# A change to a kernel

A Trainium2 kernel in raw Bass. Each change is traced through the code before it is run; then its result is given, and at the end why.

## The inputs

From the reference program:

~~~python
D_MODEL = 1024
BATCH = 1
SEQ = 512
DEPTH = 2
N_MIXERS = 2
N_GDN_LAYERS = (DEPTH + 1) // 2
N_DIFF_LAYERS = DEPTH // 2
GDN_HEADS = 8
GDN_DK = 128
GDN_DV = 128
GDN_QK = GDN_HEADS * GDN_DK
GDN_V = GDN_HEADS * GDN_DV
GDN_CONV = 4
GDN_CHUNK = 64
GDN_IN = 2 * GDN_QK + 2 * GDN_V + 2 * GDN_HEADS
DIFF_HEADS = 8
DIFF_HD = D_MODEL // (2 * DIFF_HEADS)
DIFF_IN = 3 * D_MODEL
DIFF_Q_BLOCK = 128
ROPE_THETA = 10000.0
FFN_HIDDEN = 2816
FFN_CONV = 3
DEEPNORM_ALPHA = (2.0 * DEPTH) ** 0.25
DEEPNORM_BETA = (8.0 * DEPTH) ** -0.25
LN_EPS = 1e-5
RMS_EPS = 1e-6
kernel_name = "hybrid_gdn_diffattn_convffn_deepnorm"
_drawn_inputs = setup_inputs
def setup_inputs(seed: int = 0) -> dict:
    key = jax.random.key(seed)
    ks = jax.random.split(key, 24)
    f32 = jnp.float32
    nrm = lambda k, shape, s: jax.random.normal(k, shape, f32) * s
    x = jax.random.normal(ks[0], (BATCH, SEQ, D_MODEL), f32)
    offset = jax.random.randint(ks[1], (BATCH, 1), 0, 4096, dtype=jnp.int32)
    positions = offset + jnp.arange(SEQ, dtype=jnp.int32)[None, :]
    ng, nd = N_GDN_LAYERS, N_DIFF_LAYERS
    conv_ch = 2 * GDN_QK + GDN_V
    dt = jnp.exp(jax.random.uniform(ks[2], (ng, GDN_HEADS), f32, math.log(1e-3), math.log(1e-1)))
    return {
        "x": x,
        "positions": positions,
        "gdn_w_in": nrm(ks[3], (ng, D_MODEL, GDN_IN), D_MODEL ** -0.5),
        "gdn_conv_w": nrm(ks[4], (ng, GDN_CONV, conv_ch), GDN_CONV ** -0.5),
        "gdn_a_log": jnp.log(jax.random.uniform(ks[5], (ng, GDN_HEADS), f32, 1.0, 16.0)),
        "gdn_dt_bias": dt + jnp.log(-jnp.expm1(-dt)),
        "gdn_norm_w": 1.0 + nrm(ks[6], (ng, GDN_DV), 0.02),
        "gdn_w_out": nrm(ks[7], (ng, GDN_V, D_MODEL), GDN_V ** -0.5 * DEEPNORM_BETA),
        "diff_w_in": nrm(ks[8], (nd, D_MODEL, DIFF_IN), D_MODEL ** -0.5),
        "diff_lam_q1": nrm(ks[9], (nd, DIFF_HD), 0.1),
        "diff_lam_k1": nrm(ks[10], (nd, DIFF_HD), 0.1),
        "diff_lam_q2": nrm(ks[11], (nd, DIFF_HD), 0.1),
        "diff_lam_k2": nrm(ks[12], (nd, DIFF_HD), 0.1),
        "diff_subln_w": 1.0 + nrm(ks[13], (nd, 2 * DIFF_HD), 0.02),
        "diff_w_out": nrm(ks[14], (nd, D_MODEL, D_MODEL), D_MODEL ** -0.5 * DEEPNORM_BETA),
        "ffn_w_up": nrm(ks[15], (DEPTH, D_MODEL, 2 * FFN_HIDDEN), D_MODEL ** -0.5),
        "ffn_conv_w": nrm(ks[16], (DEPTH, FFN_CONV, 2 * FFN_HIDDEN), FFN_CONV ** -0.5),
        "ffn_conv_b": nrm(ks[17], (DEPTH, 2 * FFN_HIDDEN), 0.01),
        "ffn_w_down": nrm(ks[18], (DEPTH, FFN_HIDDEN, D_MODEL), FFN_HIDDEN ** -0.5 * DEEPNORM_BETA),
        "ln_mix_g": 1.0 + nrm(ks[19], (DEPTH, D_MODEL), 0.02),
        "ln_mix_b": nrm(ks[20], (DEPTH, D_MODEL), 0.01),
        "ln_ffn_g": 1.0 + nrm(ks[21], (DEPTH, D_MODEL), 0.02),
        "ln_ffn_b": nrm(ks[22], (DEPTH, D_MODEL), 0.01),
    }
def setup_inputs(seed=0):
    import zlib
    import numpy as np
    out = dict(_drawn_inputs(seed))
    spreads = {}
    factors = {'gdn_norm_w': 24.165,
     'diff_lam_q1': 34.724,
     'diff_lam_k1': 50.096,
     'diff_lam_k2': 33.04,
     'diff_subln_w': 24.876,
     'ffn_conv_b': 8.0,
     'ln_mix_b': 3.1,
     'ln_ffn_b': 3.054,
     'diff_lam_q2': 8.0}
    for name, (base, spread) in spreads.items():
        noise = np.random.default_rng([zlib.crc32(name.encode()), seed]).standard_normal(out[name].shape)
        drawn = base * np.exp(spread * noise) if base else spread * noise
        out[name] = __import__('jax').numpy.asarray(drawn.astype(out[name].dtype))
    for name, factor in factors.items():
        out[name] = (out[name] * factor).astype(out[name].dtype)
    return out
~~~

## The kernel

This version passes the check below. Parts that the changes do not touch are left out, as marked.

~~~python
from contextlib import ExitStack
import math
import numpy as np
import concourse.bass as bass
from concourse import mybir
F32 = mybir.dt.float32
F32R = mybir.dt.float32r
I32 = mybir.dt.int32
ALU = mybir.AluOpType
ACT = mybir.ActivationFunctionType
AX = mybir.AxisListType
ds = bass.ds
P = 128
T = 512
NT = T // P
D = 1024
KT = D // P
HEADS = 8
PAIRS = HEADS // 2
HD = 64
FFN = 2816
JT = FFN // P
DEPTH = 2
ALPHA = (2.0 * DEPTH) ** 0.25
# ... lines 25 to 31 left out
RAW = 4
LEVELS = [2, 4, 8, 16, 32, 64]
GDN_AHEAD = HEADS - 1
ATT_AHEAD = HEADS - 2
DOWN_PARTS = [(0, 8), (8, 8), (16, 6)]
C_GDN_IN = 0
C_GDN_OUT = C_GDN_IN + 4 * HEADS
# ... lines 39 to 55 left out
BOTH = (0, 1)
def numbered(keys):
    return {k: i + 1 for i, k in enumerate(keys)}, len(keys)
# ... lines 59 to 78 left out
def build(nc, a):
    ctx = ExitStack()
    with ctx:
# ... lines 82 to 85 left out
        xT = sb("xT", [P, KT, T])
# ... lines 87 to 99 left out
        ident = sb("ident", [P, P])
        upto = sb("upto", [P, P])
        after = sb("after", [P, P])
# ... lines 103 to 110 left out
        gdec = sb("gdec", [P, NT, HEADS])
# ... lines 112 to 114 left out
        heads_row = sb("heads_row", [P, 2, HEADS])
        small = sb("small", [P, 16])
        eps = sb("eps", [P, 3])
        lamv = sb("lamv", [P, 4, HD])
# ... lines 119 to 126 left out
        x_in = place("uh0", 0, "x_in", [P, NT, D])
        rows = place("uh", 0, "rows", [P, 5, P])
        w_ab = place("uh", 2, "w_ab", [P, KT, 2 * HEADS])
        pos_i = place("uh", 3, "pos_i", [P, T], I32)
# ... lines 131 to 133 left out
        inv_f = place("uh", 7, "inv_f", [P, 1])
# ... lines 135 to 138 left out
        qT, kT, vT, gT = ([place("y", 4 * e + i, f"{n}T{e}", [P, T]) for e in BOTH] for i, n in enumerate("qkvg"))
# ... lines 140 to 144 left out
        GL, GU, MB, ER, DT, DD, LT, TM, TT, RW, RV, QD = (pair(n, i) for i, n in enumerate(
            ["GL", "GU", "MB", "ER", "DT", "DD", "LT", "TM", "TT", "RW", "RV", "QD"]))
        PB, WN, KD, AT, LM = GL, GU, MB, DT, DD
        S_V = pair("SV", 12, (P, 2, P))
        v_tok = place("y", 0, "v_tok", [P, NT, D])
# ... lines 150 to 163 left out
        bank = [ctx.enter_context(nc.psum_tensor(f"bank{i}", [P, T], F32)) for i in range(8)]
# ... lines 165 to 167 left out
        hi_ready, lo_ready, chunk_done = sem("hi_ready"), sem("lo_ready"), sem("chunk_done")
        bank_read = [sem("bank_read0"), sem("bank_read1")]
        x_loaded, params_loaded, stored = sem("x_loaded"), sem("params_loaded"), sem("stored")
        masks_ready, eps_ready = sem("masks_ready"), sem("eps_ready")
        turned, turned_out = sem("turned"), sem("turned_out")
        x_split = sem("x_split")
        x_hi_ready = sem("x_hi_ready")
        vec_turned, vec_ready = sem("vec_turned"), sem("vec_ready")
        ab_psum, ab_dve, ab_act = sem("ab_psum"), sem("ab_dve"), sem("ab_act")
# ... lines 177 to 187 left out
        def wait_read(eng, r, half_t):
            eng.wait_ge(bank_read[r % 2], half_t + 2)
# ... lines 190 to 206 left out
        w_gdn = a["gdn_w_in"][0]
# ... lines 208 to 210 left out
        def split_hi(act, base, it, r):
            act.wait_ge(raw_loaded[r % RAW], 16 * (base // RAW + it + r // RAW + 1))
            if not (isinstance(it, int) and base + RAW * it + r < 2):
                act.wait_ge(chunk_done, base + RAW * it + r - 1)
            nc.scalar.activation(w_hi[:, r % 2, :], raw[:, r % RAW, :], ACT.Copy).then_inc(hi_ready, 1)
        def split_lo(dve, base, it, r):
            dve.wait_ge(hi_ready, base + RAW * it + r + 1)
            nc.vector.tensor_tensor(w_lo[:, r % 2, :], raw[:, r % RAW, :], w_hi[:, r % 2, :].bitcast(F32),
                                    ALU.subtract).then_inc(lo_ready, 1)
        def products(out, r, k0, n, total, rhs_hi, rhs_lo):
# ... lines 221 to 227 left out
            last.then_inc(chunk_done, 1)
        block = ctx.enter_context(nc.Block())
        @block.sync
        def _(sp):
            def load(base, it, r, src, first=False):
                if not first:
                    sp.wait_ge(lo_ready, base + RAW * it + r - 3)
                nk, nn = src.shape[1], src.shape[2]
                dst = raw[:, r % RAW, 0:nk * nn].rearrange("p (k n) -> p k n", k=nk)
                sp.dma_start(dst, src).then_inc(raw_loaded[r % RAW], 16)
            def load_gdn(it, r, first=False):
                tile = ORDER[r % RAW] * HEADS + r // RAW
                load(C_GDN_IN, 2 * it, r, tile_of(w_gdn, (2 * it + tile) * P), first)
# ... lines 241 to 254 left out
            for i in range(NT):
                sp.dma_start(x_in[:, i, :], a["x"][0, i * P:(i + 1) * P, :]).then_inc(x_loaded, 16)
# ... lines 257 to 264 left out
            with sp.Fori(0, 2) as it:
                for r in range(4):
                    load(C_V, it, r, w_att[r * 2 * P:(r + 1) * 2 * P, ds(2 * D + it * T, T)]
                         .rearrange("(k p) n -> p k n", p=P))
            with sp.Fori(0, PAIRS) as it:
                for r in range(4):
                    load(C_QK, it, r, tile_of(w_att, (r % 2) * D + (2 * it + r // 2) * P))
            load_out(C_ATT_OUT, a["diff_w_out"][0])
            load_up(1)
            load_down(1)
            out_t = yT[:, :, :].rearrange("p k t -> p (k t)").rearrange("p (i d) -> p i d", i=NT)
            for i in range(NT):
                sp.wait_ge(turned_out, 2 * (i + 1))
                sp.dma_start(a["out"][0, i * P:(i + 1) * P, :], out_t[:, i, :]).then_inc(stored, 16)
# ... lines 279 to 308 stand in the diff
                ins.then_inc(masks_ready, 1)
                pool.wait_ge(masks_ready, m[0])
            def select(view, op, fill, base, pattern, cm):
                made(nc.gpsimd.affine_select(out=view, in_=view, compare_op=op, fill=fill, base=base,
                                             pattern=pattern, channel_multiplier=cm))
            made(nc.gpsimd.memset(ident[:, :], 0.0))
            select(ident[:, :], ALU.not_equal, 1.0, 0, [[-1, P]], 1)
            made(nc.gpsimd.memset(ones[:, :], 1.0))
            made(nc.gpsimd.memset(upto[:, :], 1.0))
            select(upto[:, :], ALU.is_ge, 0.0, 0, [[1, P]], -1)
            made(nc.gpsimd.memset(after[:, :], 1.0))
            select(after[:, :], ALU.is_gt, 0.0, 0, [[-1, P]], 1)
            made(nc.gpsimd.memset(mean_d[:, :], 1.0 / D))
            made(nc.gpsimd.memset(mean_h[:, :], 1.0 / P))
            made(nc.gpsimd.memset(level[:, :, :], 0.0))
            for i, s in enumerate([1] + LEVELS):
# ... lines 325 to 337 left out
            assert m[0] == N_MASKS
# ... lines 339 to 342 left out
            pool.wait_ge(ab_dve, AB_DVE)
            pool.wait_ge(x_split, KT)
            pool.wait_ge(vec_ready, 5)
# ... lines 346 to 348 left out
            with pool.Fori(0, PAIRS) as it:
                for e in BOTH:
# ... lines 351 to 354 left out
                    nc.gpsimd.tensor_tensor(GU[e][:, :, :], rep(upto[:, :]), bc(gdec, h), ALU.mult).then_inc(d_pool, 1)
                    nc.gpsimd.tensor_tensor(GL[e][:, :, :], rep(after[:, :]), bc(gdec, h), ALU.mult).then_inc(d_pool, 1)
                    nc.gpsimd.tensor_tensor(MB[e][:, :, :], rep(after[:, :]), bc(beta, h), ALU.mult).then_inc(d_pool, 1)
# ... lines 358 to 362 left out
                    nc.gpsimd.tensor_tensor(DT[e][:, :, :], DT[e][:, :, :], rep(upto[:, :]),
# ... lines 364 to 371 left out
                    nc.gpsimd.tensor_tensor(TT[e][:, :, :], TT[e][:, :, :], rep(ident[:, :]),
# ... lines 373 to 396 left out
            def ln_start(i):
                if i in (0, 2):
                    pool.wait_ge(chunk_done, C_GDN_OUT if i == 0 else C_ATT_OUT)
                else:
                    pool.wait_ge(chunk_done, C_DOWN[i // 2])
# ... lines 402 to 410 left out
                                        ALU.mult).then_inc(rope_pool, 1)
            def take_v(g):
                nc.gpsimd.tensor_copy(vh[:, :, :], v_tok[:, :, ds(g * P, P)]).then_inc(v_head, 1)
            rope_cos(0, 0)
            rope_cos(0, 1)
            take_v(0)
            with pool.Fori(0, HEADS - 1) as h:
                for kind in range(2):
                    rope_cos(h + 1, kind)
                pool.wait_ge(t_pe, 1 + TP_N * h + TP["pv"])
                take_v(h + 1)
            ln_start(2)
# ... lines 423 to 436 stand in the diff
            act.wait_ge(ab_dve, 3)
            nc.scalar.activation(z, z, ACT.Exp, scale=-1.0).then_inc(ab_act, 1)
            nc.scalar.activation(ab[:, 1, :, HEADS:], b_in, ACT.Exp, scale=-1.0).then_inc(ab_act, 1)
            act.wait_ge(ab_act, 1)
            nc.scalar.activation(z, z, ACT.Ln, bias=ones[:, 0:1]).then_inc(ab_act, 1)
            nc.scalar.activation(heads_row[:, 0, :], heads_row[:, 0, :], ACT.Exp).then_inc(ab_act, 1)
            act.wait_ge(ab_psum, 6)
            nc.scalar.activation(bege[:, :, :], bank[2][:, 64:96].rearrange("p (n h) -> p n h", n=NT),
                                 ACT.Exp).then_inc(ab_act, 1)
            nc.scalar.activation(kdecs[:, :, :], bank[2][:, 96:128].rearrange("p (n h) -> p n h", n=NT),
                                 ACT.Exp).then_inc(ab_act, 1)
            act.wait_ge(lam_dve, 2)
            nc.scalar.activation(small[:, 2:4], small[:, 0:2], ACT.Exp).then_inc(lam_act, 1)
            for i, t in enumerate((sin, cos)):
                act.wait_ge(rope_dve, 2 + 8 * (i + 1))
                nc.scalar.activation(t[:, :], t[:, :], ACT.Sin).then_inc(rope_act, 1)
            def tap(h, r):
                act.wait_ge(chunk_done, 4 * h + r + 1)
                act.wait_ge(in_act, 1 + IA_N * h + (IA["q silu"] if r == 3 else 0))
                nc.scalar.activation(scr[:, r % 2, :], bank[r % 2][:, :], ACT.Copy,
                                     scale=gcw(3, (r - 1) * 8 + h)).then_inc(in_act, 1)
            def silu(h, e, r):
                dst = (qT, kT, vT)[r - 1][e]
                wait_read(act, r, 2 * h + r // 2)
                nc.scalar.activation(dst[:, :], scr[:, r % 2, :], ACT.Silu).then_inc(in_act, 1)
                if r < 3:
                    act.wait_ge(in_act, 1 + IA_N * h + IA["qk"[r - 1] + " silu"])
                    nc.scalar.activation(sq_qk[r - 1][:, :], dst[:, :], ACT.Square).then_inc(in_act, 1)
            def norm_ln(h, e, i):
                act.wait_ge(in_sums, 2 * h + i + 1)
                nc.scalar.activation(sq_qk[i][:, :], X(e, i)[:, :], ACT.Ln, bias=bias_rms).then_inc(in_act, 1)
# ... lines 468 to 476 stand in the diff
                def pe(name):
                    act.wait_ge(d_pe, 1 + h * PE_N + PE_AT[name])
                for src, i, dst in (("er", 2, ER), ("d", 0, DD), ("dT", 1, DT)):
                    pe(src)
                    nc.scalar.activation(dst[e][:, :, :], v3(X(e, i)), ACT.Exp).then_inc(d_act, 1)
                silu(h, e, 3)
                pe("lt")
                nc.scalar.activation(LT[e][:, :, :], v3(X(e, 0)), ACT.Copy).then_inc(d_act, 1)
                if more:
                    split_hi(act, C_GDN_IN, h, 6)
                    gate(h + 1, 1 - e)
                    split_hi(act, C_GDN_IN, h, 7)
                    tap(h + 1, 1)
                    silu(h + 1, 1 - e, 1)
                    split_hi(act, C_GDN_IN, h, 8)
                    tap(h + 1, 2)
                pe("v0")
                nc.scalar.activation(S_V[e][:, 1, :], X(e, 1)[:, 0:P], ACT.Copy).then_inc(d_act, 1)
                pe("w")
                nc.scalar.activation(WN[e][:, :, :], v3(X(e, 0)), ACT.Copy, scale=-1.0).then_inc(d_act, 1)
                if more:
                    silu(h + 1, 1 - e, 2)
                for n in range(1, NT):
                    pe(f"v{n}")
                    nc.scalar.activation(S_V[e][:, 1, :], X(e, 1)[:, n * P:(n + 1) * P], ACT.Copy).then_inc(d_act, 1)
                    if more and n < 3:
                        norm_ln(h + 1, 1 - e, n - 1)
                pe("o")
                nc.scalar.activation(PB[e][:, :, :].rearrange("p n t -> p (n t)"), X(e, 2)[:, :],
                                     ACT.Square).then_inc(d_act, 1)
                if more:
                    split_hi(act, C_GDN_IN, h, 9)
                    tap(h + 1, 3)
                rms = LT[e][:, :, :].rearrange("p n t -> p (n t)")
                pe("ms")
                nc.scalar.activation(rms, X(e, 0)[:, :], ACT.Ln, bias=bias_rms).then_inc(d_act, 1)
                if more:
                    norm_exp(h + 1, 0)
# ... lines 515 to 522 stand in the diff
            split_hi(act, C_GDN_IN, 0, 4)
            tap(0, 2)
            silu(0, 0, 2)
            norm_ln(0, 0, 0)
            norm_ln(0, 0, 1)
            split_hi(act, C_GDN_IN, 0, 5)
            tap(0, 3)
            norm_exp(0, 0)
            norm_exp(0, 1)
            with act.Fori(0, PAIRS - 1) as it:
                for e in BOTH:
                    step(2 * it + e, e, True)
            step(HEADS - 2, 0, True)
            step(HEADS - 1, 1, False)
            def out_tiles(i, base, parts):
                n = len(parts)
                last = base + KT * n == CHUNKS
                def body(it):
                    for r in range(4 * n):
                        if not (last and isinstance(it, int) and it == 1 and r + 2 >= 4 * n):
                            split_hi(act, base, n * it, r + 2)
# ... lines 544 to 556 left out
            def norm(i):
# ... lines 558 to 561 left out
                nc.scalar.activation(scr[:, 0, :], bank[6][:, :], ACT.Copy).then_inc(ln_act, 1)
                for m in range(KT):
                    act.wait_ge(ln_dve, LN_N * i + LN["x", m])
                    nc.scalar.activation(xT[:, m, :], yT[:, m, :], ACT.Identity, bias=ln_b(i, m),
                                         scale=ln_g(i, m)).then_inc(x_hi_ready, 1)
                    if i < 2 * DEPTH - 1:
                        act.wait_ge(x_hi_ready, 2 * KT * (i + 1) + 2 * m + 1)
                        nc.scalar.activation(x_hi[:, m, :], xT[:, m, :], ACT.Copy).then_inc(x_hi_ready, 1)
            def ffn(l):
                with act.Fori(0, JT // 2) as it:
                    for r in range(4):
                        s, gate = r // 2, r % 2 == 0
                        p = JT * l + 2 * it + s
                        split_hi(act, C_UP[l], it, r + 2)
                        acc = (acc_a if gate else acc_b)[:, s, :]
                        t = 2 * it + s + (0 if gate else JT)
                        act.wait_ge(chunk_done, C_UP[l] + 4 * it + r + 1)
                        nc.scalar.activation(acc, bank[r % 2][:, :], ACT.Identity, bias=fcb(l, t),
                                             scale=fcw(l, 2, t)).then_inc(f_act, 1)
                        if gate:
                            wait_read(act, 0, T_UP[l] // 2 + 2 * it + s)
                            nc.scalar.activation(acc, acc, ACT.Silu).then_inc(f_act, 1)
                        else:
                            act.wait_ge(f_dve, 1 + 4 * p + 3)
                            nc.scalar.activation(u_hi[:, ds(2 * it + s, 1), :].rearrange("p a t -> p (a t)"), acc,
                                                 ACT.Copy).then_inc(f_act, 1)
# ... lines 588 to 592 left out
            with act.Fori(0, 2) as it:
                for r in range(4):
                    split_hi(act, C_V, it, r + 2)
                act.wait_ge(chunk_done, C_V + 4 * it + 4)
                for tb in range(NT):
                    nc.scalar.activation(v_tok[:, tb, ds(it * T, T)], bank[2 + tb][:, :], ACT.Copy).then_inc(v_out, 1)
            def take(g, kind):
                act.wait_ge(chunk_done, C_QK + 2 * g + kind + 1)
                if not (isinstance(g, int) and g == 0):
                    act.wait_ge(rope_pool, 2 * g + kind - 1)
                nc.scalar.activation(qk_raw[kind][:, :], bank[kind][:, :], ACT.Copy,
                                     scale=(HD ** -0.5 if kind == 0 else 1.0)).then_inc(bank_read[kind], 1)
            def step(it, r):
# ... lines 606 to 614 left out
                def turned_p(qb):
                    W = (qb + 1) * P
                    act.wait_ge(t_pe, 1 + h * TP_N + TP["turn", qb])
                    nc.scalar.activation(PTs[qb % 2][:, 0:W], bank[2][:, 0:W], ACT.Copy).then_inc(t_act, 1)
                exps(0)
                exps(1)
                split_hi(act, C_QK, it, 2 * r + 3)
# ... lines 622 to 625 left out
                if more:
                    take(h + 1, 0)
                    split_hi(act, C_QK, it, 2 * r + 4)
# ... lines 629 to 638 left out
            split_hi(act, C_QK, 0, 2)
# ... lines 640 to 645 left out
            out_tiles(2, C_ATT_OUT, [0])
            norm(2)
            ffn(1)
            out_tiles(3, C_DOWN[1], DOWN_PARTS)
            norm(3)
        @block.vector
        def _(dve):
            nc.vector.memset(eps[:, 0:1], RMS_EPS)
            nc.vector.memset(eps[:, 2:3], RMS_EPS * SMALL * SMALL)
            nc.vector.memset(small[:, :], 0.0)
            for i, s in enumerate([*bank_read, in_act, in_dve, d_pe, d_dve, d_act, d_pool, f_act, f_dve, v_out,
                                   t_pe, t_dve, t_act, rope_head]):
# ... lines 658 to 669 stand in the diff
                nc.vector.tensor_copy(vec[:, i, 0:nr], bank[3 + i][:, 0:nr]).then_inc(vec_ready, 1)
            dve.wait_ge(params_loaded, 16 * N_PARAMS)
            dve.wait_ge(ab_psum, 4)
            nc.vector.tensor_copy(ab[:, 0, :, :], bank[2][:, 0:64].rearrange("p (n h) -> p n h", n=NT)).then_inc(ab_dve, 1)
            dve.wait_ge(ab_dve, 1)
            a_in, z = ab[:, 0, :, 0:HEADS], ab[:, 1, :, 0:HEADS]
            row = heads_row[:, 1, :].unsqueeze(1).to_broadcast([P, NT, HEADS])
            nc.vector.tensor_tensor(a_in, a_in, row, ALU.add).then_inc(ab_dve, 1)
            dve.wait_ge(ab_dve, 2)
            nc.vector.scalar_tensor_tensor(z, a_in, -1.0, a_in, ALU.mult, ALU.max).then_inc(ab_dve, 1)
            nc.vector.tensor_scalar(a_in, a_in, 0.0, None, ALU.max).then_inc(ab_dve, 1)
            dve.wait_ge(ab_act, 2)
            nc.vector.tensor_scalar(ab[:, 1, :, HEADS:], ab[:, 1, :, HEADS:], 1.0, None, ALU.add).then_inc(ab_dve, 1)
            dve.wait_ge(ab_dve, 5)
            nc.vector.reciprocal(beta[:, :, :], ab[:, 1, :, HEADS:]).then_inc(ab_dve, 1)
            dve.wait_ge(ab_act, 4)
            nc.vector.tensor_tensor(a_in, a_in, z, ALU.add).then_inc(ab_dve, 1)
            dve.wait_ge(ab_dve, 7)
            nc.vector.scalar_tensor_tensor(gdec[:, :, :], a_in, -1.0,
                                           heads_row[:, 0, :].unsqueeze(1).to_broadcast([P, NT, HEADS]),
                                           ALU.mult, ALU.mult).then_inc(ab_dve, 1)
            dve.wait_ge(ab_act, 6)
            nc.vector.tensor_tensor(bege[:, :, :], bege[:, :, :], beta[:, :, :], ALU.mult).then_inc(ab_dve, 1)
            for i in range(2):
                ins = nc.vector.tensor_tensor(lamp[:, i, :], lamv[:, 2 * i, :], lamv[:, 2 * i + 1, :], ALU.mult)
            ins.then_inc(lam_dve, 1)
# ... lines 696 to 701 left out
            dve.wait_ge(vec_ready, 5)
            nc.vector.tensor_scalar(att_w, att_nw, 1.0 - LAM_INIT, None, ALU.mult).then_inc(lam_dve, 1)
            nc.vector.tensor_copy(ang[:, :], pos_i[:, :]).then_inc(rope_dve, 1)
            dve.wait_ge(rope_dve, 1)
            nc.vector.tensor_scalar(ang[:, :], ang[:, :], inv_f[:, 0:1], None, ALU.mult).then_inc(rope_dve, 1)
            k = 2
            for t, shift in ((sin, 0.0), (cos, 0.25)):
# ... lines 709 to 712 left out
                src = ang
                for i, part in enumerate(two_pi_parts()):
                    dve.wait_ge(rope_dve, k + 2 + i)
                    nc.vector.scalar_tensor_tensor(t[:, :], turns[:, :], -part, src[:, :], ALU.mult,
                                                   ALU.add).then_inc(rope_dve, 1)
                    src = t
# ... lines 719 to 723 left out
            def tap(h, r, j):
# ... lines 725 to 730 left out
                ins = nc.vector.scalar_tensor_tensor(acc[:, sh:T], bank[r % 2][:, 0:T - sh], gcw(3 - sh, i * 8 + h),
                                                     acc[:, sh:T], ALU.mult, ALU.add)
                ins.then_inc(in_dve if j < 2 else bank_read[r % 2], 1)
            def norms(h, e):
                for i, name in enumerate("qk"):
# ... lines 736 to 739 left out
            def step(h, e, more):
# ... lines 741 to 768 left out
                nc.vector.tensor_tensor(TM[e][:, :, :], TM[e][:, :, :], rep(ident[:, :]), ALU.add).then_inc(d_dve, 1)
# ... lines 770 to 777 left out
                if more:
                    split_lo(dve, C_GDN_IN, h, 6)
                masked(0)
                added(0)
                if more:
                    split_lo(dve, C_GDN_IN, h, 7)
# ... lines 784 to 797 left out
                if more:
                    split_lo(dve, C_GDN_IN, h, 8)
# ... lines 800 to 813 left out
                if more:
                    split_lo(dve, C_GDN_IN, h, 9)
                    for j in range(3):
                        tap(h + 1, 3, j)
                    norms(h + 1, 1 - e)
                out, slot = TM[e][:, :, :].rearrange("p n t -> p (n t)"), ds(h, 1)
                u = u_hi[:, slot, :].rearrange("p a t -> p (a t)")
                dve.wait_ge(d_act, 1 + h * ACT_N + ACT_AT["rms"])
                nc.vector.tensor_tensor(TM[e][:, :, :], v3(X(e, 2)), LT[e][:, :, :], ALU.mult).then_inc(d_dve, 1)
                own("o1")
                nc.vector.scalar_tensor_tensor(out, out, gdn_nw, gT[e][:, :], ALU.mult, ALU.mult).then_inc(d_dve, 1)
                own("og")
                nc.vector.tensor_copy(u, out).then_inc(d_dve, 1)
# ... lines 827 to 833 stand in the diff
            split_lo(dve, C_GDN_IN, 0, 4)
            for j in range(3):
                tap(0, 2, j)
            split_lo(dve, C_GDN_IN, 0, 5)
            for j in range(3):
                tap(0, 3, j)
            norms(0, 0)
            with dve.Fori(0, PAIRS - 1) as it:
                for e in BOTH:
                    step(2 * it + e, e, True)
            step(HEADS - 2, 0, True)
            step(HEADS - 1, 1, False)
            def out_tiles(i, base, parts):
                n = len(parts)
                last = base + KT * n == CHUNKS
                def body(it):
                    for r in range(4 * n):
                        if not (last and isinstance(it, int) and it == 1 and r + 2 >= 4 * n):
                            split_lo(dve, base, n * it, r + 2)
                        if r % n == n - 1:
                            m = r // n
                            dve.wait_ge(chunk_done, base + 4 * n * it + r + 1)
                            slot = ds(4 * it + m, 1)
                            nc.vector.scalar_tensor_tensor(
                                yT[:, slot, :].rearrange("p a t -> p (a t)"),
                                xT[:, slot, :].rearrange("p a t -> p (a t)"), ALPHA, bank[m % 2][:, :],
                                ALU.mult, ALU.add).then_inc(bank_read[m % 2], 1)
# ... lines 861 to 866 left out
            def norm(i):
                def own(*key):
                    dve.wait_ge(ln_dve, LN_N * i + LN[key if len(key) > 1 else key[0]])
                def lo(m):
                    if i < 2 * DEPTH - 1:
                        dve.wait_ge(x_hi_ready, 2 * KT * (i + 1) + 2 * m + 2)
                        nc.vector.tensor_tensor(x_lo[:, m, :], xT[:, m, :], x_hi[:, m, :].bitcast(F32),
                                                ALU.subtract).then_inc(x_split, 1)
# ... lines 875 to 887 left out
                nc.vector.tensor_tensor(scr[:, 1, :].rearrange("p (n t) -> p n t", n=NT),
                                        ident[:, :].unsqueeze(1).to_broadcast([P, NT, P]),
# ... lines 890 to 904 left out
            def ffn(l):
                with dve.Fori(0, JT // 2) as it:
                    for r in range(4):
                        s, gate = r // 2, r % 2 == 0
                        p = JT * l + 2 * it + s
                        split_lo(dve, C_UP[l], it, r + 2)
                        acc = (acc_a if gate else acc_b)[:, s, :]
                        t = 2 * it + s + (0 if gate else JT)
                        n0 = 4 * p + (0 if gate else 1)
                        dve.wait_ge(f_act, 1 + 4 * p + (1 if gate else 3))
# ... lines 915 to 917 left out
                        nc.vector.scalar_tensor_tensor(acc[:, 2:T], bank[r % 2][:, 0:T - 2], fcw(l, 0, t),
                                                       acc[:, 2:T], ALU.mult,
                                                       ALU.add).then_inc(bank_read[r % 2], 1)
                        if not gate:
# ... lines 922 to 933 left out
            with dve.Fori(0, 2) as it:
                for r in range(4):
                    split_lo(dve, C_V, it, r + 2)
            for c in range(2):
                nc.vector.memset(qz[c][P // 2 * (1 - c):P // 2 * (2 - c), :], 0.0)
            split_lo(dve, C_QK, 0, 2)
# ... lines 940 to 973 left out
            def step(it, r):
# ... lines 975 to 1003 left out
                split_lo(dve, C_QK, it, 2 * r + 3)
# ... lines 1005 to 1010 left out
                if more:
                    split_lo(dve, C_QK, it, 2 * r + 4)
# ... lines 1013 to 1039 left out
            ffn(1)
            out_tiles(3, C_DOWN[1], DOWN_PARTS)
            norm(3)
            out_t = yT[:, :, :].rearrange("p k t -> p (k t)").rearrange("p (i d) -> p i d", i=NT)
            for i in range(NT):
                for half in range(2):
                    j = 2 * i + half
                    dve.wait_ge(turned, KT + j + 1)
                    nc.vector.tensor_copy(out_t[:, i, half * T:(half + 1) * T],
                                          bank[j % 2][:, :]).then_inc(turned_out, 1)
        @block.tensor
        def _(pe):
# ... lines 1052 to 1081 stand in the diff
                    pe.wait_ge(bank_read[t % 2], it_tile + 1)
                products(bank[t % 2][:, :], r, k0, n, total, hi, lo)
            def block_products(b, k, rhs_hi, rhs_lo, last):
                hi, lo = (w[:, b, k * P:(k + 1) * P] for w in (w_hi, w_lo))
                out = bank[b][:, :]
                nc.tensor.matmul(out, hi, rhs_hi[:, k, :], start=(k == 0), stop=False)
                nc.tensor.matmul(out, hi, rhs_lo[:, k, :], start=False, stop=False)
                ins = nc.tensor.matmul(out, lo, rhs_hi[:, k, :], start=False, stop=last)
                if last:
                    ins.then_inc(chunk_done, 1)
            def out_ahead(base, t0, ahead, p0, p1):
                for p in range(p0, min(p1, 2 * ahead)):
                    m, k = p // ahead, p % ahead
                    if k == 0:
                        pe.wait_ge(lo_ready, base + m + 1)
                        pe.wait_ge(bank_read[m], t0 // 2 + 1)
                    block_products(m, k, u_hi, u_lo, False)
            def project(h, p0, p1):
                for p in range(p0, p1):
                    r, k = p // KT, p % KT
                    if k == 0:
                        pe.wait_ge(lo_ready, 4 * h + r + 1)
                        pe.wait_ge(bank_read[r % 2], 2 * h + r // 2 + 1)
                    block_products(r % 2, k, x_hi, x_lo, k == KT - 1)
            def square_sum(h, e, i):
                pe.wait_ge(in_act, 1 + IA_N * h + IA["qk"[i] + " sq"])
                nc.tensor.matmul(X(e, i)[:, :], ones[:, :], sq_qk[i][:, :], start=True, stop=True).then_inc(in_sums, 1)
            def step(h, e, more):
                def dve(name):
                    pe.wait_ge(d_dve, D_DVE0 + h * DVE_N + DVE_AT[name])
                def act(name):
                    pe.wait_ge(d_act, 1 + h * ACT_N + ACT_AT[name])
                def pool(name):
                    pe.wait_ge(d_pool, 1 + h * POOL_N + POOL_AT[name])
                def fill(p0, p1):
# ... lines 1117 to 1123 stand in the diff
                    for n in range(NT):
                        out = X(e, i)[:, n * P:(n + 1) * P]
                        if turn:
                            ins = nc.tensor.transpose(out, lhsT(n), ident[:, :])
                        else:
                            ins = nc.tensor.matmul(out, lhsT(n), rhs(n), start=True, stop=True)
                    ins.then_inc(d_pe, 1)
                def at(t):
                    return lambda n: t[e][:, n, :]
                def cols(t):
                    return lambda n: t[e][:, n * P:(n + 1) * P]
                pool("GU")
# ... lines 1136 to 1140 left out
                nc.tensor.matmul(X(e, 0)[:, :], upto[:, :], GL[e][:, :, :].rearrange("p n t -> p (n t)"),
                                 start=True, stop=True).then_inc(d_pe, 1)
                pe.wait_ge(in_act, 1 + IA_N * h + IA["k ln"])
                four(1, at(GL), lambda n: upto[:, :])
# ... lines 1145 to 1161 left out
                for i, s in enumerate(LEVELS):
# ... lines 1163 to 1182 left out
                S, V = S_V[e][:, 0, :], S_V[e][:, 1, :]
                for n in range(NT):
                    c = slice(n * P, (n + 1) * P)
                    ins = nc.tensor.matmul(X(e, 1)[:, c], TT[e][:, n, :], RV[e][:, n, :], start=True, stop=(n == 0))
                    if n > 0:
                        dve(f"S{n - 1}")
                        ins = nc.tensor.matmul(X(e, 1)[:, c], WN[e][:, n, :], S, start=False, stop=True)
                    ins.then_inc(d_pe, 1)
# ... lines 1191 to 1197 left out
                        nc.tensor.matmul(X(e, 2)[:, c], S, QD[e][:, n, :], start=True, stop=False)
                    act(f"v{n}")
                    if n < NT - 1:
                        nc.tensor.matmul(X(e, 0)[:, c], KD[e][:, n, :], V, start=True, stop=True)
                    nc.tensor.matmul(X(e, 2)[:, c], V, AT[e][:, n, :], start=(n == 0), stop=True).then_inc(d_pe, 1)
                    if n < NT - 1:
                        fill(p, p + 1)
                        p += 1
                    if more and n == 1:
                        square_sum(h + 1, 1 - e, 1)
                assert p == 4 * KT
# ... lines 1209 to 1215 stand in the diff
            with pe.Fori(0, PAIRS - 1) as it:
                for e in BOTH:
                    step(2 * it + e, e, True)
            step(HEADS - 2, 0, True)
            step(HEADS - 1, 1, False)
            def out_tiles(i, base, t0, parts, total, ahead=0):
                n = len(parts)
                def body(it):
                    for r in range(4 * n):
                        k0, nk = parts[r % n]
                        m = r // n
# ... lines 1227 to 1240 left out
                for j, rest in enumerate((yT[:, t, :], sq_ln[:, t % 2, :])):
                    if j == 1:
                        pe.wait_ge(sq_ready, KT * (i + 1))
                    for b in range(NT):
                        c, out = slice(b * P, (b + 1) * P), bank[7][:, NT * j + b:NT * j + b + 1]
                        nc.tensor.matmul(out, sums[:, j, c], mean_d[:, 0:1], start=True, stop=False)
                        ins = nc.tensor.matmul(out, rest[:, c], mean_d[:, 0:1], start=False, stop=True)
                ins.then_inc(ln_psum, 1)
# ... lines 1249 to 1251 left out
            def ffn(l):
                for k in range(KT):
                    pe.wait_ge(x_split, KT * (2 * l + 1) + k + 1)
                    for b in range(2):
                        if k == 0:
                            pe.wait_ge(lo_ready, C_UP[l] + b + 1)
                            pe.wait_ge(bank_read[b], T_UP[l] // 2 + 1)
# ... lines 1259 to 1265 left out
            out_tiles(0, C_GDN_OUT, T_GDN_OUT, [(0, KT)], KT, GDN_AHEAD)
            ffn(0)
            out_tiles(1, C_DOWN[0], T_DOWN[0], DOWN_PARTS, JT)
            with pe.Fori(0, 2) as it:
                for r in range(4):
# ... lines 1271 to 1273 left out
                    for k in range(2):
                        kk = 2 * r + k
                        pe.wait_ge(x_split, KT * 2 + kk + 1)
                        for tb in range(NT):
# ... lines 1278 to 1283 left out
                            ins = nc.tensor.matmul(out, x_lo[:, kk, tok], hi[:, k, :], start=False,
                                                   stop=(kk == KT - 1))
                    ins.then_inc(chunk_done, 1)
            def project_qk(g, p0, p1):
                for p in range(p0, p1):
                    kind, k = p // KT, p % KT
                    if k == 0:
                        pe.wait_ge(lo_ready, C_QK + 2 * g + kind + 1)
                        pe.wait_ge(bank_read[kind], T_QK // 2 + g + 1)
# ... lines 1293 to 1297 left out
            def step(it, r):
# ... lines 1299 to 1304 left out
                def fill(p0, p1):
                    if last:
                        out_ahead(C_ATT_OUT, T_ATT_OUT, ATT_AHEAD, p0, p1)
                    else:
                        project_qk(h + 1, p0, p1)
                def scores(qb):
# ... lines 1311 to 1313 left out
                    for c in range(2):
                        b = bank[4 + 2 * (qb % 2) + c]
                        nc.tensor.matmul(b[:, 0:W], qz[c][:, qb * P:W], kr[:, 0:W], start=True, stop=False)
                        nc.tensor.matmul(b[:, qb * P:W], ident[:, :], causal[:, :], start=False,
                                         stop=True).then_inc(t_pe, 1)
                def turn(qb):
# ... lines 1320 to 1322 left out
                    for kb_ in range(qb + 1):
                        c = slice(kb_ * P, (kb_ + 1) * P)
                        ins = nc.tensor.transpose(bank[2][:, c], Pm[qb % 2][:, c], ident[:, :])
                    ins.then_inc(t_pe, 1)
                def values(qb):
                    act("PT", qb)
                    for kb_ in range(qb + 1):
                        ins = nc.tensor.matmul(bank[3][:, qb * P:(qb + 1) * P], vh[:, kb_, :],
                                               PTs[qb % 2][:, kb_ * P:(kb_ + 1) * P], start=(kb_ == 0),
                                               stop=(kb_ == qb))
                    if qb == NT - 1:
                        ins.then_inc(t_pe, 1)
# ... lines 1335 to 1376 left out
            for i in range(NT):
                for half in range(2):
# ... lines 1379 to 1381 left out
                    if i == 0:
                        pe.wait_ge(x_hi_ready, 2 * KT * 4 + 4 * (half + 1))
                    for m in range(4):
                        ins = nc.tensor.transpose(bank[j % 2][:, m * P:(m + 1) * P],
                                                  xT[:, 4 * half + m, i * P:(i + 1) * P], ident[:, :])
                    ins.then_inc(turned, 1)
# ... lines 1388 to 1398 left out
VEC_ROWS = [122, 120, 88, 88, 96]
N_PARAMS = 1 + DEPTH * 8 + 2 + 4 + 2 + 1 + 1 + 4
N_MASKS = 2 + 1 + 2 + 2 + 2 + 1 + 3 * 7 + 2 + 2 + 3
# ... lines 1402 to 1407 left out
INPUTS = ["x", "positions", "gdn_w_in", "gdn_conv_w", "gdn_a_log", "gdn_dt_bias", "gdn_norm_w", "gdn_w_out",
          "diff_w_in", "diff_lam_q1", "diff_lam_k1", "diff_lam_q2", "diff_lam_k2", "diff_subln_w", "diff_w_out",
          "ffn_w_up", "ffn_conv_w", "ffn_conv_b", "ffn_w_down", "ln_mix_g", "ln_mix_b", "ln_ffn_g", "ln_ffn_b"]
def kernel(**inputs):
# ... lines 1412 to 1416 left out
    arrays["inv_freq"] = np.ascontiguousarray(np.tile(freq, 4)[:, None])
    aps = {n: nc.dram_tensor(f"in_{n}", v.shape, mybir.dt.from_np(v.dtype), kind="ExternalInput").ap()
           for n, v in arrays.items()}
    aps["out"] = nc.dram_tensor("out_x", (1, T, D), F32, kind="ExternalOutput").ap()
# ... lines 1421 to 1423 left out
~~~

## The check

Each version is built for the chip and then run in the instruction-level simulator with its race detector on. The run must end, and the outputs must be finite and agree with the reference within bounds. A version can fail by a data race, a semaphore race, a deadlock, NaN or inf, wrong values, a read of memory that it has not written, or a refusal by the build. The simulator fills memory that was never written with NaN and refuses most reads of bytes that still belong to an earlier tile.

## Change 1, to the kernel above

~~~diff
--- before.py
+++ after.py
@@ -279,30 +279,6 @@
             sp.wait_ge(stored, 16 * NT)
         @block.gpsimd
         def _(pool):
-            n = [0]
-            def param(dst, src):
-                nc.gpsimd.dma_start(dst, src).then_inc(params_loaded, 16)
-                n[0] += 1
-            param(w_ab[:, :, :], w_gdn[:, 4 * D:4 * D + 2 * HEADS].rearrange("(k p) n -> p k n", p=P))
-            for l in range(DEPTH):
-                for j in range(2):
-                    param(rows[44 * j:44 * j + 44, l, :], a["ffn_conv_w"][l, j].rearrange("(t p) -> t p", p=P))
-                param(rows[44 * l:44 * l + 44, 2, :], a["ffn_conv_w"][l, 2].rearrange("(t p) -> t p", p=P))
-                param(rows[44 * l:44 * l + 44, 3, :], a["ffn_conv_b"][l].rearrange("(t p) -> t p", p=P))
-                for i, (g, b) in enumerate((("ln_mix_g", "ln_mix_b"), ("ln_ffn_g", "ln_ffn_b"))):
-                    param(rows[88 + 8 * l:96 + 8 * l, i, :], a[g][l].rearrange("(t p) -> t p", p=P))
-                    param(rows[104 + 8 * l:112 + 8 * l, i, :], a[b][l].rearrange("(t p) -> t p", p=P))
-            param(rows[120:121, 0, :], a["gdn_norm_w"])
-            param(rows[121:122, 0, :], a["diff_subln_w"])
-            for j in range(4):
-                param(rows[24 * j:24 * j + 24, 4, :], a["gdn_conv_w"][0, j].rearrange("(t p) -> t p", p=P))
-            param(heads_row[:, 0, :], a["gdn_a_log"][0].partition_broadcast(P))
-            param(heads_row[:, 1, :], a["gdn_dt_bias"][0].partition_broadcast(P))
-            param(pos_i[:, :], a["positions"][0].partition_broadcast(P))
-            param(inv_f[:, :], a["inv_freq"])
-            for i, v in enumerate(("diff_lam_q1", "diff_lam_k1", "diff_lam_q2", "diff_lam_k2")):
-                param(lamv[:, i, :], a[v][0].partition_broadcast(P))
-            assert n[0] == N_PARAMS
             m = [0]
             def made(ins):
                 m[0] += 1
@@ -423,14 +399,43 @@
             ln_start(3)
         @block.scalar
         def _(act):
+            n = [0]
+            def param(dst, src):
+                nc.scalar.dma_start(dst, src).then_inc(params_loaded, 16)
+                n[0] += 1
+            param(w_ab[:, :, :], w_gdn[:, 4 * D:4 * D + 2 * HEADS].rearrange("(k p) n -> p k n", p=P))
+            for l in range(DEPTH):
+                for j in range(2):
+                    param(rows[44 * j:44 * j + 44, l, :], a["ffn_conv_w"][l, j].rearrange("(t p) -> t p", p=P))
+                param(rows[44 * l:44 * l + 44, 2, :], a["ffn_conv_w"][l, 2].rearrange("(t p) -> t p", p=P))
+                param(rows[44 * l:44 * l + 44, 3, :], a["ffn_conv_b"][l].rearrange("(t p) -> t p", p=P))
+                for i, (g, b) in enumerate((("ln_mix_g", "ln_mix_b"), ("ln_ffn_g", "ln_ffn_b"))):
+                    param(rows[88 + 8 * l:96 + 8 * l, i, :], a[g][l].rearrange("(t p) -> t p", p=P))
+                    param(rows[104 + 8 * l:112 + 8 * l, i, :], a[b][l].rearrange("(t p) -> t p", p=P))
+            param(rows[120:121, 0, :], a["gdn_norm_w"])
+            param(rows[121:122, 0, :], a["diff_subln_w"])
+            for j in range(4):
+                param(rows[24 * j:24 * j + 24, 4, :], a["gdn_conv_w"][0, j].rearrange("(t p) -> t p", p=P))
+            param(heads_row[:, 0, :], a["gdn_a_log"][0].partition_broadcast(P))
+            param(heads_row[:, 1, :], a["gdn_dt_bias"][0].partition_broadcast(P))
+            param(pos_i[:, :], a["positions"][0].partition_broadcast(P))
+            param(inv_f[:, :], a["inv_freq"])
+            for i, v in enumerate(("diff_lam_q1", "diff_lam_k1", "diff_lam_q2", "diff_lam_k2")):
+                param(lamv[:, i, :], a[v][0].partition_broadcast(P))
+            assert n[0] == N_PARAMS
             act.wait_ge(eps_ready, 1)
+            for r in range(2):
+                split_hi(act, 0, 0, r)
             for m in range(KT):
                 act.wait_ge(turned, m + 1)
-                nc.scalar.activation(xT[:, m, :], bank[m % 2][:, :], ACT.Copy).then_inc(x_hi_ready, 1)
+                nc.scalar.activation(xT[:, m, :], bank[2 + m % 6][:, :], ACT.Copy).then_inc(x_hi_ready, 1)
                 act.wait_ge(x_hi_ready, 2 * m + 1)
                 nc.scalar.activation(x_hi[:, m, :], xT[:, m, :], ACT.Copy).then_inc(x_hi_ready, 1)
-            for r in range(2):
-                split_hi(act, 0, 0, r)
+            def gate(h, e):
+                act.wait_ge(chunk_done, 4 * h + 1)
+                nc.scalar.activation(gT[e][:, :], bank[0][:, :], ACT.Silu).then_inc(bank_read[0], 1)
+            split_hi(act, C_GDN_IN, 0, 2)
+            gate(0, 0)
             act.wait_ge(masks_ready, N_MASKS)
             act.wait_ge(params_loaded, 16 * N_PARAMS)
             z, b_in = ab[:, 1, :, 0:HEADS], ab[:, 0, :, HEADS:]
@@ -468,9 +473,6 @@
             def norm_exp(h, i):
                 act.wait_ge(in_act, 1 + IA_N * h + IA["qk"[i] + " ln"])
                 nc.scalar.activation(sq_qk[i][:, :], sq_qk[i][:, :], ACT.Exp, scale=-0.5).then_inc(in_act, 1)
-            def gate(h, e):
-                act.wait_ge(chunk_done, 4 * h + 1)
-                nc.scalar.activation(gT[e][:, :], bank[0][:, :], ACT.Silu).then_inc(bank_read[0], 1)
             def step(h, e, more):
                 def v3(b):
                     return b[:, :].rearrange("p (n t) -> p n t", n=NT)
@@ -515,8 +517,6 @@
                     norm_exp(h + 1, 1)
                 act.wait_ge(d_act, 1 + h * ACT_N + ACT_AT["ln"])
                 nc.scalar.activation(rms, rms, ACT.Exp, scale=-0.5).then_inc(d_act, 1)
-            split_hi(act, C_GDN_IN, 0, 2)
-            gate(0, 0)
             split_hi(act, C_GDN_IN, 0, 3)
             tap(0, 1)
             silu(0, 0, 1)
@@ -658,12 +658,13 @@
                 start = D_DVE0 if s is d_dve else R_DVE0 if s is rope_head else 1 + NT if s is v_out else 1
                 nc.vector.memset(scr[:, 0, i:i + 1], 0.0).then_inc(s, start)
             nc.vector.memset(eps[:, 1:2], LN_EPS).then_inc(eps_ready, 1)
+            for r in range(2):
+                split_lo(dve, 0, 0, r)
             for m in range(KT):
                 dve.wait_ge(x_hi_ready, 2 * m + 2)
                 nc.vector.tensor_tensor(x_lo[:, m, :], xT[:, m, :], x_hi[:, m, :].bitcast(F32),
                                         ALU.subtract).then_inc(x_split, 1)
-            for r in range(2):
-                split_lo(dve, 0, 0, r)
+            split_lo(dve, 0, 0, 2)
             for i in range(5):
                 dve.wait_ge(vec_turned, i + 1)
                 nr = VEC_ROWS[i]
@@ -827,7 +828,6 @@
                 own("hi")
                 nc.vector.tensor_tensor(u_lo[:, slot, :].rearrange("p a t -> p (a t)"), out, u.bitcast(F32),
                                         ALU.subtract).then_inc(d_dve, 1)
-            split_lo(dve, C_GDN_IN, 0, 2)
             split_lo(dve, C_GDN_IN, 0, 3)
             for j in range(3):
                 tap(0, 1, j)
@@ -1052,30 +1052,12 @@
             pe.wait_ge(masks_ready, 2)
             pe.wait_ge(x_loaded, 16 * NT)
             for m in range(KT):
-                if m >= 2:
-                    pe.wait_ge(x_hi_ready, 2 * (m - 2) + 1)
+                if m >= 6:
+                    pe.wait_ge(x_hi_ready, 2 * (m - 6) + 1)
                 for i in range(NT):
-                    ins = nc.tensor.transpose(bank[m % 2][:, i * P:(i + 1) * P], x_in[:, i, m * P:(m + 1) * P],
+                    ins = nc.tensor.transpose(bank[2 + m % 6][:, i * P:(i + 1) * P], x_in[:, i, m * P:(m + 1) * P],
                                               ident[:, :])
                 ins.then_inc(turned, 1)
-            pe.wait_ge(params_loaded, 16 * N_PARAMS)
-            for i in range(5):
-                nr = VEC_ROWS[i]
-                nc.tensor.transpose(bank[3 + i][:, 0:nr], rows[0:nr, i, :], ident[0:nr, 0:nr]).then_inc(vec_turned, 1)
-            pe.wait_ge(x_hi_ready, 2 * KT)
-            for i in range(NT):
-                for k in range(KT):
-                    ins = nc.tensor.matmul(bank[2][:, 16 * i:16 * i + 16], xT[:, k, i * P:(i + 1) * P], w_ab[:, k, :],
-                                           start=(k == 0), stop=(k == KT - 1))
-                ins.then_inc(ab_psum, 1)
-            pe.wait_ge(masks_ready, N_MASKS)
-            pe.wait_ge(ab_dve, 8)
-            g = gdec[:, :, :].rearrange("p n h -> p (n h)")
-            nc.tensor.matmul(bank[2][:, 64:96], upto[:, :], g, start=True, stop=True).then_inc(ab_psum, 1)
-            nc.tensor.matmul(bank[2][:, 96:128], after[:, :], g, start=True, stop=True).then_inc(ab_psum, 1)
-            pe.wait_ge(x_split, KT)
-            pe.wait_ge(ab_act, 6)
-            pe.wait_ge(vec_ready, 5)
             def tile(base, it4, it_tile, r, t, k0=0, n=KT, total=KT, hi=x_hi, lo=x_lo):
                 pe.wait_ge(lo_ready, base + RAW * it4 + r + 1)
                 if k0 == 0:
@@ -1117,7 +1099,7 @@
                     if more:
                         project(h + 1, p0, p1)
                     else:
-                        if p0 == 0:
+                        if p0 <= GDN_AHEAD - 1 < p1:
                             pe.wait_ge(d_dve, D_DVE0 + h * DVE_N)
                         out_ahead(C_GDN_OUT, T_GDN_OUT, GDN_AHEAD, p0, p1)
                 def four(i, lhsT, rhs, turn=False):
@@ -1209,7 +1191,28 @@
                 act("sq")
                 nc.tensor.matmul(X(e, 0)[:, :], mean_h[:, :], PB[e][:, :, :].rearrange("p n t -> p (n t)"),
                                  start=True, stop=True).then_inc(d_pe, 1)
-            project(0, 0, 3 * KT)
+            for k in range(KT):
+                pe.wait_ge(x_split, k + 1)
+                project(0, k, k + 1)
+            pe.wait_ge(params_loaded, 16 * N_PARAMS)
+            for i in range(5):
+                nr = VEC_ROWS[i]
+                nc.tensor.transpose(bank[3 + i][:, 0:nr], rows[0:nr, i, :], ident[0:nr, 0:nr]).then_inc(vec_turned, 1)
+            pe.wait_ge(x_hi_ready, 2 * KT)
+            for i in range(NT):
+                for k in range(KT):
+                    ins = nc.tensor.matmul(bank[2][:, 16 * i:16 * i + 16], xT[:, k, i * P:(i + 1) * P], w_ab[:, k, :],
+                                           start=(k == 0), stop=(k == KT - 1))
+                ins.then_inc(ab_psum, 1)
+            project(0, KT, 2 * KT)
+            pe.wait_ge(masks_ready, N_MASKS)
+            pe.wait_ge(ab_dve, 8)
+            g = gdec[:, :, :].rearrange("p n h -> p (n h)")
+            nc.tensor.matmul(bank[2][:, 64:96], upto[:, :], g, start=True, stop=True).then_inc(ab_psum, 1)
+            nc.tensor.matmul(bank[2][:, 96:128], after[:, :], g, start=True, stop=True).then_inc(ab_psum, 1)
+            project(0, 2 * KT, 3 * KT)
+            pe.wait_ge(ab_act, 6)
+            pe.wait_ge(vec_ready, 5)
             square_sum(0, 0, 0)
             project(0, 3 * KT, 4 * KT)
             square_sum(0, 0, 1)
~~~

### Trace

1. The hunks, in order.
 - gpsimd and scalar: the `param` DMAs (`rows`, `w_ab`, `heads_row`, `pos_i`, `inv_f`, `lamv`; semaphore `params_loaded`) move from the Pool queue to the ACT queue.
 - scalar: `split_hi` 0 and 1 go before the x loop. That loop reads `bank[2 + m % 6]`. `gate` is defined earlier, and `split_hi` 2 and `gate(0, 0)` go before the parameter work. Touched: `w_hi`, `xT`, `x_hi`, `gT[0]`, bank 0, `hi_ready`, `bank_read[0]`.
 - vector: `split_lo` 0 and 1 go before the x_lo loop, and `split_lo` 2 right after it (`w_lo`, `lo_ready`).
 - tensor: x transposes use banks 2 to 7 with a wait from m = 6.
 - tensor, `fill`: the `d_dve` wait moves to the call that holds p = 6.
 - tensor, prologue: `project` of chunks 0, 1, 2 is interleaved with the vector transposes (banks 3 to 7) and the ab matmuls (bank 2).

2. Parameter DMAs. The count is 1 + 2·8 + 2 + 4 + 2 + 1 + 1 + 4 = 31, which is `N_PARAMS`; every reader printed waits `16 * N_PARAMS`, the total, so completion order among the DMAs does not matter. Is any DMA illegal on ACT? The Trainium skill's DMA page ties cast and accumulate to GpSimd; a plain copy may be issued from ACT. `pos_i` is int32, as is `positions`, and the rest are fp32, so there is no cast. Source and destination shapes are unchanged. Does Pool rely on having issued them? Its printed prologue only makes masks before `ab_dve`, `x_split` and `vec_ready`; those waits follow readers of the parameters.
 `n = [0]` in the scalar function is used by `param` only, during these calls, and later `n` names are local to `step` and `out_tiles`.

3. x transposes. m = 0..5 write banks 2..7, m = 6 writes bank 2, m = 7 bank 3. m = 6 waits `x_hi_ready` ≥ 1, the increment of the copy that read bank 2 for m = 0; m = 7 waits 3, the copy of m = 1. ACT increments this semaphore alone, twice per m, and each second one follows `wait_ge(x_hi_ready, 2 * m + 1)`. The banks are released correctly. ACT reading one bank while PE writes another is not a collision.

4. Start-up cycle? ACT waits `eps_ready`, which DVE sets before any wait on ACT. `split_hi` 0 and 1 need `raw_loaded` ≥ 16 and skip `chunk_done` because r < 2. SP's exact order of first loads is left out; its printed waits before `stored` concern `lo_ready` and `turned_out`, and `load` with r = 4 needs only `lo_ready` ≥ 1, which DVE's `split_lo` 0 gives. DVE waits `hi_ready` 1 and 2, both set ahead of ACT's x loop, and then x_lo follows x_hi. No cycle there.

5. Chunk 0. PE runs `wait_ge(x_split, k + 1)` then `project(0, k, k + 1)`. At k = 0 it waits `lo_ready` ≥ 1 and `bank_read[0]` ≥ 1; the latter comes from the DVE memset. `start` is set only at k = 0, nothing else is written to bank 0 meanwhile, and `chunk_done` becomes 1 at k = 7. `x_split` k + 1 follows `x_hi_ready` 2k + 2, so both x_hi[k] and x_lo[k] exist.

6. Chunk 2's weights and the gate. ACT's `split_hi(…, 2)` waits `raw_loaded[2]` ≥ 16 and `chunk_done` ≥ 1, so w_hi[0] is free. DVE's `split_lo` 2 waits `hi_ready` 3, which follows the same `chunk_done`, so w_lo[0] is free. Does chunk 0 need anything behind these? It needs `x_split` 8, which DVE posts before `split_lo` 2, and not `vec_ready`; the chain advances. `gate(0, 0)` waits `chunk_done` 1, reads bank 0 and raises `bank_read[0]` from 1 to 2. Its increment follows PE's wait for 1, so it cannot meet that wait in place of the memset.

7. Does `gT[0]` overwrite prologue data? It is `place("y", 3, …)`, now written before the rope and ab work. Printed prologue tensors lie in `uh` or `uh0`. The placements on lines 131 to 133 and 135 to 138 are left out, so a prologue tensor in `y` cannot be ruled out from print; no printed line shows one.

8. Vector transposes and ab. PE reaches them after `x_split` 8, which stands behind `x_hi_ready` 16 and thus all eight ACT reads of banks 2 to 7. Transposes into banks 3 to 7 and ab matmuls into bank 2 therefore meet no pending read. DVE copies from 3 + i only after `vec_turned` i + 1, and PE does not rewrite those banks until `vec_ready` ≥ 5.
 Bank 2: DVE copies columns 0:64 after `ab_psum` 4. PE writes 64:128 after `ab_dve` 8, well past that copy. ACT reads after `ab_psum` 6. `square_sum(0, 0, 0)` comes after `ab_act` 6 and `vec_ready` 5, so even if X lies in these banks their readers are done.

9. Chunks 1 and 2 in the chain. Chunk 1 needs `lo_ready` 2 and `bank_read[1]` 1, both present. PE then waits `ab_dve` 8: DVE gets there from `ab_psum` 4 (before chunk 1), `ab_act` 2 and 4. ACT reaches these four after the gate, `masks_ready` and `params_loaded`, with only `ab_dve` 3 and its own `ab_act` 1 between. ACT then waits `ab_psum` 6, which PE posts after `ab_dve` 8. Chunk 2 needs `lo_ready` 3 and `bank_read[0]` 2, from step 6. `split_hi` 3 needs `chunk_done` 2. No wait returns on itself.

10. A removed indirect order: chunk 1 formerly came after PE's `vec_ready` 5, and ACT's `tap(0, 1)` reads `gcw` from `vec` after only `chunk_done` 2. Is `vec` ready? ACT first executes `act.wait_ge(rope_dve, 2 + 8 * (i + 1))`, 10 and 18. DVE issues every rope operation after `dve.wait_ge(vec_ready, 5)`. So `rope_dve` 18 implies all five copies landed. DVE's own taps come after the same wait. `ones` for `square_sum` is covered by PE's `masks_ready` N_MASKS, still ahead of it; `gate` needs no mask or parameter.

11. The relaxed wait in `fill`. For h = 7, `out_ahead` takes m = p // 7, k = p % 7. p = 0..5 reads u_hi and u_lo slots 0..5; p = 6 reads slot 6; p = 7..13 repeats 0..6. The call containing p = 6 waits `D_DVE0 + 7 * DVE_N` before its products, covering head 6. What covers slot 5? PE's step 6 executed `dve(f"S{n - 1}")`, a value above `D_DVE0 + 6 * DVE_N`, so DVE's head 5, ending with its u_lo write, is complete. Weights are covered at k = 0 by `lo_ready` 33 and 34; banks by `bank_read[m]` ≥ 32 // 2 + 1 = 17, reached after 16 reads plus the initial 1. A split call cannot pass p = 6 without the wait, since the ranges ascend.

12. Operands: ACT reads PSUM banks and writes fp32 SBUF, PE writes PSUM in fp32, and each matmul stays in one bank; all legal on the Trainium skill's PSUM page. No allocation grows.

13. Weighing. Each moved write has a chain to its next reader. The riskiest new access is ACT's early read of `vec` in `tap(0, 1)` relative to the removed PE wait, closed by `act.wait_ge(rope_dve, 2 + 8 * (i + 1))` behind `dve.wait_ge(vec_ready, 5)`. The relaxed `d_dve` wait is closed by step 6's S waits. The remaining doubt is a left-out placement under `gT[0]`. The forecast is a pass.

Verdict before the run: it passes the check (chance of passing: 85 in 100).

### Result

The version passed the check.

## Why change 1 passed

A near version failed with a data race:

~~~text
PsumBankConflict: PSUM bank conflict (core 0): PE WRITE(bank0) and the earlier Activation READ(bank0) both use PSUM bank 0, partitions 0-31, and nothing orders them: the earlier instruction is Activation instruction #46 and engine PE is only synchronized with Activation instructions through #44.
Prior Instruction I-1305 : ACT Activation wait:S[turned]>=7 out=[dt.float32@xT_set+3072:[[4096, 128], [1, 512]]] in=[dt.float32@bank0_set:[[512, 128], [1, 512]], 0, 1, 0] func=ActivationFunctionType.Copy  update:S[x_hi_ready]++1
[cut]
~~~

From that version to this one:

~~~diff
--- before.py
+++ after.py
@@ -429,5 +429,5 @@
             for m in range(KT):
                 act.wait_ge(turned, m + 1)
-                nc.scalar.activation(xT[:, m, :], bank[m % 2][:, :], ACT.Copy).then_inc(x_hi_ready, 1)
+                nc.scalar.activation(xT[:, m, :], bank[2 + m % 6][:, :], ACT.Copy).then_inc(x_hi_ready, 1)
                 act.wait_ge(x_hi_ready, 2 * m + 1)
                 nc.scalar.activation(x_hi[:, m, :], xT[:, m, :], ACT.Copy).then_inc(x_hi_ready, 1)
@@ -1053,8 +1053,8 @@
             pe.wait_ge(x_loaded, 16 * NT)
             for m in range(KT):
-                if m >= 2:
-                    pe.wait_ge(x_hi_ready, 2 * (m - 2) + 1)
+                if m >= 6:
+                    pe.wait_ge(x_hi_ready, 2 * (m - 6) + 1)
                 for i in range(NT):
-                    ins = nc.tensor.transpose(bank[m % 2][:, i * P:(i + 1) * P], x_in[:, i, m * P:(m + 1) * P],
+                    ins = nc.tensor.transpose(bank[2 + m % 6][:, i * P:(i + 1) * P], x_in[:, i, m * P:(m + 1) * P],
                                               ident[:, :])
                 ins.then_inc(turned, 1)
~~~

The easiest place to break was the start of chunk 0. PE now issues `project(0, k, k + 1)` into bank 0 behind `pe.wait_ge(x_split, k + 1)` and, at k = 0, `lo_ready` and `bank_read[0]`, while ACT may still be copying later transposes of x out of PSUM. What keeps it right is that x goes through `bank[2 + m % 6]`, banks 2 to 7, on both PE and ACT, so banks 0 and 1 belong to the projection alone. Reuse of banks 2 and 3 at m = 6 and 7 is held by `pe.wait_ge(x_hi_ready, 2 * (m - 6) + 1)`.

The near version used `bank[m % 2]`. Its message names ACT's read of bank 0 with `wait:S[turned]>=7`, which is m = 6, against a PE write of bank 0. The writing instruction is cut from the message; it is likely chunk 0's first matmul, since `x_split` ≥ 1 adds only the copies of m = 0, and the last transpose's wait, `2 * (m - 2) + 1` at m = 7, orders PE only through the xT copy of m = 5, two ACT instructions before that read, as #44 is before #46. The transpose for m = 6 cannot be it, because that read waits for this transpose.

The deciding rule is in the message: two engines on one bank and the same partitions must be ordered. The Trainium skill's PSUM page states the same by bank and quadrant. In the old order `pe.wait_ge(x_hi_ready, 2 * KT)` stood before the first projection.

On a chip. No chip run of this version is shown, and a pass in the simulator leaves that open.

The trace in hindsight. Steps 3 and 5 decided it: x in banks 2 to 7, with "nothing else is written to bank 0 meanwhile". Step 5 did not say that ACT's x copies still run then, and step 13 ranked `vec` as the riskiest access instead of bank 0.

The recounts hold: 31 parameters, waits 1 and 3 on `x_hi_ready`, `rope_dve` 10 and 18, 17 for `bank_read`.

Step 7 left open whether a prologue tensor on a left-out line shares the place of `gT[0]`; the pass settles that for the simulator. Steps 4 and 11 rest partly on left-out lines: SP's first loads, and the values of `DVE_N`, `DVE_AT` and `T_GDN_OUT`.

To carry over. When a projection is started per slice before a whole staging loop has finished, check that its PSUM banks are disjoint from those the staging loop's reader still uses, or that a wait covers that reader's last read of the bank.
